# A change to a kernel

A Trainium2 kernel in raw Bass. Each change is traced through the code before it is run; then its result is given, and at the end why.

## The inputs

From the reference program:

~~~python
D_MODEL = 1024
BATCH = 1
SEQ = 2048
DEPTH = 1
GRID_W = 64
CTX_LEN = 256
RET_HEAD_DIM = 128
RET_WIDTH = D_MODEL // 2
RET_HEADS = RET_WIDTH // RET_HEAD_DIM
RET_CHUNK = 128
RET_EPS = 1e-5
ROPE_BASE = 10000.0
RWKV_HEAD_DIM = 64
RWKV_WIDTH = D_MODEL // 2
RWKV_HEADS = RWKV_WIDTH // RWKV_HEAD_DIM
DECAY_LORA = 64
ICLR_LORA = 64
GATE_LORA = 128
RWKV_EPS = 64e-5
N_EXPERTS = 16
EXPERT_FF = 1024
CAPACITY_FACTOR = 2
N_MOD = 6
NORM_EPS = 1e-6
STATE_SIZES = (RET_WIDTH, RET_WIDTH, RWKV_WIDTH, RWKV_WIDTH, DECAY_LORA, ICLR_LORA)
QUERY_SIZES = (RET_WIDTH, RET_WIDTH, RWKV_WIDTH, GATE_LORA, 2 * D_MODEL)
STATE_COLS = sum(STATE_SIZES)
IN_COLS = STATE_COLS + sum(QUERY_SIZES)
SHIFT_STATE_COLS = 2 * RWKV_WIDTH + DECAY_LORA + ICLR_LORA
SHIFT_QUERY_COLS = RWKV_WIDTH + GATE_LORA
SHIFT_COLS = SHIFT_STATE_COLS + SHIFT_QUERY_COLS
kernel_name = 'hybrid_retention_rwkv7_ecmoe_dit_layer'
_drawn_inputs = setup_inputs
def setup_inputs(seed: int = 0) -> dict:
    key = jax.random.key(seed)
    ks = iter(jax.random.split(key, 32))
    f32 = jnp.float32
    def nrm(shape, scale):
        return scale * jax.random.normal(next(ks), shape, f32)
    L, D = DEPTH, D_MODEL
    ret_init = jnp.log(-jnp.log1p(-(2.0 ** (-5.0 - jnp.arange(RET_HEADS, dtype=f32)))))
    return {
        'x': nrm((BATCH, SEQ, D), 1.0),
        'c': nrm((BATCH, D), 1.0),
        'ctx': nrm((BATCH, CTX_LEN, D), 1.0),
        'c_ctx': nrm((D,), 1.0),
        'w_mod': nrm((L, D, N_MOD * D), 0.5 * D ** -0.5),
        'b_mod': nrm((L, N_MOD * D), 0.02),
        'norm_g': 1.0 + nrm((L, 4, D), 0.05),
        'w_in': nrm((L, D, IN_COLS), D ** -0.5),
        'ret_log_decay': ret_init[None, None, :] + nrm((L, 2, RET_HEADS), 0.1),
        'ret_gn_g': 1.0 + nrm((L, RET_WIDTH), 0.05),
        'rwkv_mu': jax.random.uniform(next(ks), (L, 2, SHIFT_COLS), f32, 0.0, 0.5),
        'rwkv_k_k': 0.85 + nrm((L, RWKV_WIDTH), 0.05),
        'rwkv_k_a': 1.0 + nrm((L, RWKV_WIDTH), 0.05),
        'rwkv_r_k': nrm((L, RWKV_WIDTH), 0.1),
        'rwkv_w0': jax.random.uniform(next(ks), (L, 2, RWKV_WIDTH), f32, -6.0, 0.0),
        'rwkv_w2': nrm((L, 2, DECAY_LORA, RWKV_WIDTH), 0.5 * DECAY_LORA ** -0.5),
        'rwkv_a0': nrm((L, 2, RWKV_WIDTH), 0.1),
        'rwkv_a2': nrm((L, 2, ICLR_LORA, RWKV_WIDTH), ICLR_LORA ** -0.5),
        'rwkv_g2': nrm((L, GATE_LORA, RWKV_WIDTH), GATE_LORA ** -0.5),
        'rwkv_ln_g': 1.0 + nrm((L, RWKV_WIDTH), 0.05),
        'rwkv_ln_b': nrm((L, RWKV_WIDTH), 0.02),
        'w_br_ret': nrm((L, RET_WIDTH, D), RET_WIDTH ** -0.5),
        'w_br_rwkv': nrm((L, RWKV_WIDTH, D), RWKV_WIDTH ** -0.5),
        'w_out': nrm((L, D, D), D ** -0.5),
        'w_router': nrm((L, D, N_EXPERTS), D ** -0.5),
        'w_gate': nrm((L, N_EXPERTS, D, EXPERT_FF), D ** -0.5),
        'w_up': nrm((L, N_EXPERTS, D, EXPERT_FF), D ** -0.5),
        'w_down': nrm((L, N_EXPERTS, EXPERT_FF, D), EXPERT_FF ** -0.5),
    }
def setup_inputs(seed=0):
    import zlib
    import numpy as np
    out = dict(_drawn_inputs(seed))
    spreads = {}
    factors = {'rwkv_ln_b': 7.867, 'rwkv_a0': 3.592, 'rwkv_w2': 2.667}
    for name, (base, spread) in spreads.items():
        noise = np.random.default_rng([zlib.crc32(name.encode()), seed]).standard_normal(out[name].shape)
        drawn = base * np.exp(spread * noise) if base else spread * noise
        out[name] = jnp.asarray(drawn.astype(out[name].dtype))
    for name, factor in factors.items():
        out[name] = (out[name] * factor).astype(out[name].dtype)
    return out
~~~

## The kernel

This version passes the check below. Parts that the changes do not touch are left out, as marked.

~~~python
from contextlib import ExitStack
import numpy as np
import concourse.bass as bass
from concourse import mybir
F32 = mybir.dt.float32
F32R = mybir.dt.float32r
BF16 = mybir.dt.bfloat16
I32 = mybir.dt.int32
U32 = mybir.dt.uint32
ALU = mybir.AluOpType
ACT = mybir.ActivationFunctionType
AX = mybir.AxisListType
P = 128
D = 1024
# ... lines 15 to 17 left out
NT = TOK // P
# ... lines 19 to 21 left out
HALF = 512
# ... lines 23 to 29 left out
Z_RK, Z_RV, Z_K, Z_V, Z_WA, Z_GD, Z_RQ, Z_R, Z_RG, Z_MG = 0, 4, 8, 12, 16, 17, 18, 22, 26, 30
NZ = 46
START = 0
class Room:
# ... lines 34 to 51 left out
    def sem(self, name, start=None):
        self.sems.append((self.nc.alloc_semaphore(f"{self.tag}__{name}"), self.start if start is None else start))
# ... lines 54 to 97 left out
def rwkv_chunks(nc, T, hold):
    C, HC, NG, GH, LEV, B = P, 64, 2, 4, 5, 4
    SLABS = 2 * NT
    LAST = SLABS - 1
    with Room(nc, "rwc") as room:
        sb, sem = room.sb, room.sem
        ident = hold["ident"]
        ident2 = sb("ident2", [P, HC])
        ident2b = sb("ident2b", [P, HC], BF16)
        ones32 = sb("ones32", [P, 32])
        quad = sb("quad", [P, 2, 4, HC])
        level = sb("level", [P, 2, LEV, HC])
        first = sb("first", [P, 2, HC])
        firstb = sb("firstb", [P, 2, HC], BF16)
# ... lines 112 to 118 left out
        sg, L, D, D2, e_bk, e_rho, e_al, av, kd, bb, bon = [sb(n, [P, 4, C]) for n in (
            "sg", "L", "D", "D2", "e_bk", "e_rho", "e_al", "av", "kd", "bb", "bon")]
        AR = [sb(f"AR{u}", [P, 4, 2, C]) for u in range(B)]
        beta, kappa = [sb(n, [P, 4, C]) for n in ("beta", "kappa")]
        BK = [sb(f"BK{u}", [P, WH, 4, HC]) for u in range(B)]
        beta_t, kappa_t, v_t = [[sb(f"{n}{u}", [P, HALF]) for u in range(B)] for n in ("beta_t", "kappa_t", "v_t")]
        ATb, Tb, TTb, Xb, ErH, TTh = [sb(n, [P, NG, GH, HC], BF16) for n in ("ATb", "Tb", "TTb", "Xb", "ErH", "TTh")]
        T32, TT32, ImT, Er = [sb(n, [P, NG, GH, HC]) for n in ("T32", "TT32", "ImT", "Er")]
        Gr = [sb(f"Gr{u}", [P, NG, GH, HC]) for u in range(2)]
        R, U, yo = [[sb(f"{n}{t}", [P, 4 * WD]) for t in range(2)] for n in ("R", "U", "yo")]
        TTm = sb("TTm", [P, NG, GH, HC])
# ... lines 130 to 142 left out
        side = lambda s: slice(HC * s, HC * s + HC)
# ... lines 144 to 146 left out
        exists = lambda j: 0 <= j < SLABS
        const_in, scan_in, low_ok, zero_ok, copy_ok = [sem(n) for n in ("const_in", "scan_in", "low_ok", "zero_ok", "copy_ok")]
        lds, lws, low_in = [[sem(f"{n}{d}") for d in range(2)] for n in ("lds", "lws", "low_in")]
        N = dict(um=1, am=1, m1=2, trm=3, bonm=1, t0m=2, xm=2 * LEV, tm=2 * LEV, ttm=LEV, em=2, gm=6, vm0=1, vm1=1, rhm0=1, rhm1=1, uum0=1, uum1=1, ym0=1, ym1=1, sm0=1, sm1=1,
                 m1d=4, xb0=2, tt0=2, xd=2 * LEV, ed=2, erc=2, gd=6, hadd0=1, hadd1=1, hup0=1, hup1=1,
                 scan=1, kd1=1, dd=1, kd2=1, dd2=1, bd=1, fld=1, dld=1, betad=1, kappad=1,
                 atb=2, tbc=2 * LEV, ttc=LEV - 1, t32=2, tt32=1, sgu=1, asg=1, eal=1, erho=1, ebk=1, fex=1, trc=3, bonc=1,
                 rhc0=1, rhc1=1, uc0=1, uc1=1, yc0=1, yc1=1, al=1, rho=1, bonp=1, imt=2, tth=1, tti=1)
        S = {n: sem(n) for n in N}
# ... lines 156 to 159 left out
        def at(name, j, k=None):
            return N[name] * j + (N[name] if k is None else k) + START
# ... lines 162 to 165 left out
        def _(sp):
# ... lines 167 to 173 left out
            def load(j):
# ... lines 175 to 181 left out
                for n in names:
                    rows = T[n][:, ds(c, C)].rearrange("(q p) t -> p q t", p=P)
                    if n != "vS":
                        sp.dma_start(ld[d][n][:, :, :], rows).then_inc(lds[d], 16)
                        continue
                    sp.dma_start(ld[d][n][0:HC, :, :], rows[0:HC, :, :]).then_inc(lds[d], 16)
                    for s in range(2):
                        sp.dma_start(ld[d][n][HC:P, :, side(s)], rows[HC:P, :, side(1 - s)]).then_inc(lds[d], 16)
# ... lines 190 to 192 left out
            def store_rows(j, t):
                s = turn_of(j, t)
                sp.wait_ge(S[f"yc{t}"], at(f"yc{t}", j))
                heads = T["y"][j % 2, ds(slab_at(j) + HC * s, HC), :].rearrange("t (q e c) -> t e q c", q=4, e=2)
# ... lines 197 to 202 left out
            for s in range(2):
                sp.dma_start(first[side(s), :, :], T["first"][0:HC, :, 0:HC]).then_inc(const_in, 16)
                sp.dma_start(quad[side(s), :, :, :], T["quad"][0:HC, :, :, 0:HC]).then_inc(const_in, 16)
                sp.dma_start(level[side(s), :, :, :], T["level"][0:HC, :, 0:LEV, 0:HC]).then_inc(const_in, 16)
# ... lines 207 to 209 left out
            for h in range(SLABS + 3):
                if h + 2 < SLABS:
                    for n in ("am", "kd1", "kd2", "bd", "al", "rho", "bonp", "trm"):
                        sp.wait_ge(S[n], at(n, h))
                    load(h + 2)
                if h < SLABS:
# ... lines 216 to 220 left out
                if h == SLABS - 6:
# ... lines 222 to 227 left out
                    with nc.allow_non_contiguous_dma("decays of a head pair over the halves of the partitions, channel parameters over partitions"):
# ... lines 229 to 234 left out
            for t in range(2):
                sp.wait_ge(y_out[t], 32 * SLABS + START)
            sp.wait_ge(b_out, 16 * SLABS + START)
        @block.gpsimd
        def _(gp):
# ... lines 240 to 252 left out
            def bonus(j):
                gp.wait_ge(lds[j % 2], 16 * NLD * (j // 2 + 1) + START)
                gp.wait_ge(S["kd2"], at("kd2", j))
# ... lines 256 to 266 left out
            def residue(j, g):
# ... lines 268 to 270 left out
                gp.tensor_tensor(ImT[:, g, :, :], ident2[:, None, :].to_broadcast([P, GH, HC]), T32[:, g, :, :],
                                 ALU.subtract).then_inc(S["imt"], 1)
            def rounded_inverse(j):
# ... lines 274 to 277 left out
                gp.tensor_tensor(TTm[:, :, :, :].rearrange("p g h c -> p (g h) c"), TT32[:, :, :, :].rearrange("p g h c -> p (g h) c"),
                                 ident2[:, None, :].to_broadcast([P, NG * GH, HC]), ALU.subtract).then_inc(S["tti"], 1)
# ... lines 280 to 283 left out
            for h in range(SLABS):
# ... lines 285 to 292 left out
        def _(act):
            cp = lambda out, in_, n: act.activation(out, in_, ACT.Copy).then_inc(S[n], 1)
            def decays(j):
                act.wait_ge(S["um"], at("um", j))
                if j:
                    act.wait_ge(S["dd2"], at("dd2", j - 1))
                act.activation(sg[:, :, :], f4(PB[1]), ACT.Sigmoid).then_inc(S["sgu"], 1)
# ... lines 300 to 306 left out
            def scale_bk(j):
# ... lines 308 to 311 left out
                act.activation(e_bk[:, :, :], x1[:, :, :], ACT.Exp, scale=s1).then_inc(S["ebk"], 1)
# ... lines 313 to 322 left out
            def carry(j):
                act.wait_ge(S["fld"], at("fld", j))
                if j >= B:
                    act.wait_ge(S["hup0"], at("hup0", j - B))
                act.activation(F[j % B][:, :, :, :], fl[:, :, :, None].to_broadcast([P, 2, 4, WD]), ACT.Exp, scale=-DEC).then_inc(S["fex"], 1)
            def coupling(j, g):
                act.wait_ge(S["m1d"], at("m1d", j, 2 * g + 2))
                if j:
                    act.wait_ge(S["xm"], at("xm", j - 1))
                cp(ATb[:, g, :, :], BK[j % B][:, GH * g:GH * g + GH, 0, :], "atb")
            def turned(j, k):
                act.wait_ge(S["trm"], at("trm", j, k + 1))
                if j >= B:
                    act.wait_ge(S["sm1"], at("sm1", j - B))
                dst, src = ((v_t, TTP), (beta_t, XB[0]), (kappa_t, XB[1]))[k]
                cp(dst[j % B][:, :], src[:, :], "trc")
            def bonus(j):
                act.wait_ge(S["bonm"], at("bonm", j))
                if j:
                    act.wait_ge(b_out, 16 * j + START)
                cp(bo[:, :], XB[0][:, 0:C], "bonc")
            def copies(l, j):
                for g in range(NG):
                    if l:
                        act.wait_ge(S["tm"], at("tm", j, 2 * (l - 1) + g + 1))
                    else:
                        act.wait_ge(S["t0m"], at("t0m", j, g + 1))
                    cp(Tb[:, g, :, :], h4(TP[g]), "tbc")
                if l:
                    act.wait_ge(S["ttm"], at("ttm", j, l))
                    cp(TTb[:, :, :, :].rearrange("p g h c -> p (g h c)"), TTP[:, :], "ttc")
            def right_side(j, t):
                act.wait_ge(S[f"rhm{t}"], at(f"rhm{t}", j))
                cp(R[t][:, :], PB[t][:, 0:256], f"rhc{t}")
            def solved(j, t):
                act.wait_ge(S[f"uum{t}"], at(f"uum{t}", j))
                cp(U[t][:, :], PB[t][:, 0:256], f"uc{t}")
            def outputs(j, t):
                act.wait_ge(S[f"ym{t}"], at(f"ym{t}", j))
                if j:
                    act.wait_ge(y_out[t], 32 * j + START)
                cp(yo[t][:, :], PB[t][:, 256:512], f"yc{t}")
            def inverses(j):
                for g in range(NG):
                    act.wait_ge(S["tm"], at("tm", j, 2 * LEV - 1 + g))
                    if j:
                        act.wait_ge(S["em"], at("em", j - 1, g + 1))
                        act.wait_ge(S["imt"], at("imt", j - 1, g + 1))
                    cp(T32[:, g, :, :], h4(TP[g]), "t32")
                act.wait_ge(S["ttm"], at("ttm", j))
                if j:
                    act.wait_ge(S["gd"], at("gd", j - 1))
                    act.wait_ge(S["tth"], at("tth", j - 1))
                cp(TT32[:, :, :, :].rearrange("p g h c -> p (g h c)"), TTP[:, :], "tt32")
            decays(0)
            learning(0)
            scale_bk(0)
            scale_al(0)
            scale_rho(0)
            carry(0)
            act.wait_ge(const_in, 16 * NCONST + START)
            act.activation(ident2b[:, :], ident2[:, :], ACT.Copy).then_inc(copy_ok, 1)
            act.activation(firstb[:, :, :], first[:, :, :], ACT.Copy).then_inc(copy_ok, 1)
            for g in range(NG):
                coupling(0, g)
            for k in range(3):
                turned(0, k)
            decays(1)
            learning(1)
            bonus(0)
            copies(0, 0)
            for h in range(SLABS + 2):
                n, inverting, prepare = h + 1, h < SLABS, h + 1 < SLABS
                if exists(h - 2):
                    right_side(h - 2, 1)
                if inverting:
                    copies(1, h)
                if exists(h - 2):
                    solved(h - 2, 1)
                if prepare:
                    scale_bk(n)
                if inverting:
# ... lines 405 to 410 stand in the diff
                    copies(3, h)
                if prepare:
                    scale_rho(n)
                if exists(h - 2):
                    outputs(h - 2, 1)
                if exists(h - 1):
# ... lines 417 to 435 stand in the diff
                if h + 2 < SLABS:
                    learning(h + 2)
                if prepare:
                    bonus(n)
        @block.vector
        def _(ve):
            tt = ve.tensor_tensor
            def running(j):
                ve.wait_ge(S["sgu"], at("sgu", j))
                if j:
                    ve.wait_ge(S["dld"], at("dld", j - 1))
                ve.tensor_tensor_scan(L[:, :, :].rearrange("p q t -> p (q t)"), scanm[:, :, :].rearrange("p q t -> p (q t)"),
                                      sg[:, :, :].rearrange("p q t -> p (q t)"), 0.0, ALU.mult, ALU.add).then_inc(S["scan"], 1)
            def key1(j):
                ve.wait_ge(lds[j % 2], 16 * NLD * (j // 2 + 1) + START)
                ve.wait_ge(S["asg"], at("asg", j))
                if j:
                    ve.wait_ge(S["bonp"], at("bonp", j - 1))
                ve.scalar_tensor_tensor(kd[:, :, :], av[:, :, :], -1.0, ld[j % 2]["kka"][:, :, :], ALU.add, ALU.mult).then_inc(S["kd1"], 1)
            def centred(j):
                ve.wait_ge(S["scan"], at("scan", j))
                if j:
                    for n in ("ebk", "eal", "erho"):
                        ve.wait_ge(S[n], at(n, j - 1))
                tt(halves(D), halves(L), halves(L)[:, :, :, 31:32].to_broadcast([P, 4, 2, HC]), ALU.subtract).then_inc(S["dd"], 1)
            def key2(j):
                ve.wait_ge(S["kd1"], at("kd1", j))
                tt(kd[:, :, :], kd[:, :, :], ld[j % 2]["kS"][:, :, :], ALU.add).then_inc(S["kd2"], 1)
            def exclusive(j):
                ve.wait_ge(S["dd"], at("dd", j))
                tt(D2[:, :, :], D[:, :, :], sg[:, :, :], ALU.subtract).then_inc(S["dd2"], 1)
            def removal(j):
                ve.scalar_tensor_tensor(bb[:, :, :], av[:, :, :], -1.0, ld[j % 2]["kkn"][:, :, :], ALU.mult, ALU.mult).then_inc(S["bd"], 1)
            def carried(j):
                d = j % 2
                upto, after = halves(L)[:, :, :, 31], halves(D)[:, :, :, HC - 1]
                enter, leave = (upto, after) if d == 0 else (after, upto)
                s, o = turn_of(j, 0), turn_of(j, 1)
                if j:
                    ve.wait_ge(S["fex"], at("fex", j - 1))
                if j >= 2:
                    ve.wait_ge(S["dld"], at("dld", j - 2))
                tt(fl[:, 0, :], enter[:, :, s], dl[d][:, :], ALU.add)
# ... lines 479 to 491 stand in the diff
            def masked(j, z):
                ve.wait_ge(S["m1"], at("m1", j, z + 1))
                if j >= B:
                    ve.wait_ge(S["ym1"], at("ym1", j - B))
                for o in range(2):
                    tt(BK[j % B][:, GH * z + o:GH * z + o + 3:2, :, :].rearrange("p q k c -> p q (k c)"),
                       MB[z][o][:, :].rearrange("p (q m) -> p q m", q=2),
                       quad[:, j % 2, :, :].rearrange("p k c -> p (k c)")[:, None, :].to_broadcast([P, 2, 4 * HC]), ALU.mult).then_inc(S["m1d"], 1)
            def seeds(j, g):
                ve.wait_ge(S["atb"], at("atb", j, g + 1))
                if j:
                    ve.wait_ge(S["ttm"], at("ttm", j - 1))
                tt(Xb[:, g, :, :], ATb[:, g, :, :], firstb[:, j % 2, None, :].to_broadcast([P, GH, HC]), ALU.mult).then_inc(S["xb0"], 1)
                ve.wait_ge(S["xb0"], at("xb0", j, g + 1))
                tt(TTb[:, g, :, :], Xb[:, g, :, :], ident2b[:, None, :].to_broadcast([P, GH, HC]), ALU.add).then_inc(S["tt0"], 1)
            def levels(l, j):
                for g in range(NG):
                    ve.wait_ge(S["xm"], at("xm", j, 2 * l + g + 1))
                    tt(Xb[:, g, :, :], h4(XB[g]), level[:, j % 2, l, None, :].to_broadcast([P, GH, HC]), ALU.mult).then_inc(S["xd"], 1)
            def errors(j, g):
                ve.wait_ge(S["em"], at("em", j, g + 1))
                ve.wait_ge(S["imt"], at("imt", j, g + 1))
                tt(Er[:, g, :, :], h4(RB[g]), ImT[:, g, :, :], ALU.add).then_inc(S["ed"], 1)
            def rounded_error(j, g):
                ve.wait_ge(S["ed"], at("ed", j, g + 1))
                ve.tensor_copy(ErH[:, g, :, :], Er[:, g, :, :]).then_inc(S["erc"], 1)
            def refine(r, j, g):
                ve.wait_ge(S["gm"], at("gm", j, 2 * r + g + 1))
                if r == 2:
                    ve.wait_ge(S["tti"], at("tti", j))
                tt(Gr[j % 2][:, g, :, :], h4(RB[g]), (TTm if r == 2 else TT32)[:, g, :, :], ALU.add).then_inc(S["gd"], 1)
            def state(j, t):
                d = j % 2
                u, k = (j, 1) if t == 0 else (j + 2, 0)
                ve.wait_ge(S[f"sm{t}"], at(f"sm{t}", j))
                tt(H[d][:, :, :], EB[:, 0:256].rearrange("p (q c) -> p q c", q=4), Hb[d][:, :, :], ALU.add).then_inc(S[f"hadd{t}"], 1)
                ve.wait_ge(S["fex"], at("fex", u))
                ve.wait_ge(S[f"hadd{t}"], at(f"hadd{t}", j))
                tt(Hb[d][:, :, :], H[d][:, :, :], F[u % B][:, k, :, :], ALU.mult).then_inc(S[f"hup{t}"], 1)
            ve.wait_ge(scan_in, 16 + START)
            running(0)
            for part in (key1, centred, key2, exclusive, removal):
# ... lines 534 to 539 stand in the diff
            for z in range(2):
                masked(0, z)
            for g in range(NG):
                seeds(0, g)
            running(1)
            for h in range(SLABS + 2):
                n, inverting, prepare = h + 1, h < SLABS, h + 1 < SLABS
                if inverting:
                    levels(0, h)
                if exists(h - 1):
                    refine(1, h - 1, 0)
                    refine(1, h - 1, 1)
                if prepare:
                    centred(n)
                if inverting:
# ... lines 555 to 577 stand in the diff
                    masked(n, 0)
                if exists(h - 1):
                    state(h - 1, 0)
                if prepare:
                    masked(n, 1)
                    for g in range(NG):
                        seeds(n, g)
                if inverting:
                    for g in range(NG):
                        errors(h, g)
                        rounded_error(h, g)
                    refine(0, h, 0)
                    refine(0, h, 1)
                if h + 2 < SLABS:
                    running(h + 2)
        @block.tensor
        def _(pe):
            mm = pe.matmul
            def decays(j):
                d = j % 2
                pe.wait_ge(lws[d], 32 * (j // 2 + 1) + START)
                if j:
                    pe.wait_ge(S["asg"], at("asg", j - 1))
                if j >= 4:
                    pe.wait_ge(S["yc1"], at("yc1", j - 4))
                for q in range(4):
                    m = mm(f4(PB[1])[:, q, :], w2[:, d, q * P:q * P + P], wS[d][:, :], start=True, stop=True)
                m.then_inc(S["um"], 1)
            def learning(j):
                d = j % 2
                pe.wait_ge(S["sgu"], at("sgu", j))
                for q in range(4):
                    m = mm(f4(PB[1])[:, q, :], a2[:, d, q * P:q * P + P], aS[d][:, :], start=True, stop=True)
                m.then_inc(S["am"], 1)
            def pairs(j, z):
                u = j % B
                if z == 0:
                    for n in ("betad", "kappad", "al", "rho"):
                        pe.wait_ge(S[n], at(n, j))
                    if j:
                        pe.wait_ge(S["xd"], at("xd", j - 1))
                elif j:
                    pe.wait_ge(S["t32"], at("t32", j - 1))
                for q in (2 * z, 2 * z + 1):
                    for k, src in enumerate((beta, kappa)):
                        for e in range(2):
                            for s in range(2):
                                c = 256 * (q % 2) + 128 * k
                                m = mm(MB[z][s][side(e ^ s), c:c + 128].rearrange("p (a c) -> p a c", a=2), src[side(e), q, side(e ^ s)],
                                       AR[u][side(e), q, :, side(s)], start=True, stop=True)
                m.then_inc(S["m1"], 1)
            def turn(j, k):
                if k == 0:
                    pe.wait_ge(lds[j % 2], 16 * NLD * (j // 2 + 1) + START)
                    if j:
                        pe.wait_ge(S["tt32"], at("tt32", j - 1))
                else:
                    pe.wait_ge(S["m1d"], at("m1d", j, k))
                dst, src = ((TTP, ld[j % 2]["vS"]), (XB[0], beta), (XB[1], kappa))[k]
                for q in range(4):
                    m = pe.transpose(f4(dst)[:, q, :], src[:, q, :], ident[:, :])
                m.then_inc(S["trm"], 1)
            def bonus(j):
                pe.wait_ge(S["trc"], at("trc", j, 2))
                pe.wait_ge(S["bonp"], at("bonp", j))
                for q in range(4):
                    m = mm(XB[0][32 * q:32 * q + 32, 0:C], ones32[:, :], bon[:, q, :], start=True, stop=True, skip_group_check=True)
                m.then_inc(S["bonm"], 1)
            def inverse_seed(j):
                pe.wait_ge(S["m1d"], at("m1d", j))
                pe.wait_ge(S["trc"], at("trc", j, 1))
                for g in range(NG):
                    pe.wait_ge(S["tt0"], at("tt0", j, g + 1))
                    for h in range(GH):
                        for z in map(side, range(2)):
                            mm(h4(TP[g])[z, h, :], TTb[z, g, h, :], ident2b[z, :], start=(h == 0), stop=False, skip_group_check=True)
                    for z in map(side, range(2)):
                        m = mm(TTP[z, 256 * g:256 * g + 256], ident2b[z, :], TTb[z, g, :, :].rearrange("p h c -> p (h c)"),
                               start=(g == 0), stop=False, skip_group_check=True)
                    m.then_inc(S["t0m"], 1)
# ... lines 658 to 667 left out
            def double(l, j):
                for g in range(NG):
# ... lines 670 to 676 left out
                    for h in range(GH):
                        c = 256 * g + HC * h
                        for z in map(side, range(2)):
                            m = mm(TTP[z, c:c + HC], Xb[z, g, h, :], TTb[z, g, h, :], start=False, stop=l == LEV - 1, skip_group_check=True)
# ... lines 681 to 740 left out
            def state(j, t):
# ... lines 742 to 746 left out
                for key, val in ((kappa_t[u], v_t[u]), (beta_t[u], U[t])):
                    for q in range(4):
                        for e in range(2):
                            r = side(e ^ s)
                            m = mm(EB[side(e), part(0, q)], key[r, head(q, e)], val[r, part(0, q) if val is U[t] else head(q, e)],
                                   start=(val is not U[t] and q == 0), stop=val is U[t], skip_group_check=True)
# ... lines 753 to 762 left out
            decays(0)
# ... lines 764 to 773 left out
            decays(1)
# ... lines 775 to 777 left out
            for h in range(SLABS + 2):
                p, n, inverting, prepare = h - 1, h + 1, h < SLABS, h + 1 < SLABS
# ... lines 780 to 818 left out
                if h + 2 < SLABS:
                    decays(h + 2)
                if inverting:
                    double(4, h)
                if prepare:
# ... lines 824 to 826 left out
                if prepare:
# ... lines 828 to 831 left out
                if prepare:
# ... lines 833 to 836 left out
                if prepare:
# ... lines 838 to 840 left out
                if h + 2 < SLABS:
# ... lines 842 to 844 left out
                if prepare:
                    bonus(n)
def rwkv_mix(nc, T, hold, carry):
    NL, W, NB, NM, NS, NG, B = LAT // P, 512, LAT // 512, KT, 4, 4, 3
# ... lines 849 to 853 left out
    with Room(nc, "mix") as room:
        sb, sem = room.sb, room.sem
        ident, ln, eps = hold["ident"], carry["ln"], sb("eps", [P, 1])
        spread = carry["spread"]
        y = [carry["y0"]] + [sb(f"y{u}", [P, 2, HALF]) for u in range(1, B)]
# ... lines 859 to 865 left out
        raw = [carry["yr"], sb("yw", [P, 4, W])]
# ... lines 867 to 872 left out
        y_in = [carry["y_in"]] + [sem(f"y_in{u}") for u in range(1, B)]
        rows_in = [sem(f"rows_in{u}") for u in range(B)]
        w_in, gate_in, raw_in = carry["w_in"], [sem(f"gate_in{u}") for u in range(NG)], carry["raw_in"]
# ... lines 876 to 1109 left out
        def _(act):
# ... lines 1111 to 1124 left out
            def weighted(t):
                u = t % 2
                act.wait_ge(y_turned, t + 1 + START)
                if t == 0:
                    act.wait_ge(carry["const_in"], 48)
# ... lines 1130 to 1187 left out
        def _(pe):
            def spread_bonus(t):
                if t == 0:
                    pe.wait_ge(carry["const_in"], 48)
# ... lines 1192 to 1265 left out
def mixer_output(nc, T, top, hold):
    NL, NW = LAT // P, 6
    with Room(nc, "mxo") as room:
# ... lines 1269 to 1292 left out
        (turned, h_ok, parted, ev_ok, logged, mx_ok, sub_ok, ex_ok, den_ok, rden_ok, af_ok, ar_ok, a_turned, a_ok) = [sem(n) for n in (
            "turned", "h_ok", "parted", "ev_ok", "logged", "mx_ok", "sub_ok", "ex_ok", "den_ok", "rden_ok", "af_ok", "ar_ok", "a_turned", "a_ok")]
        wsrc = T["w_out"][0].rearrange("(k p) d -> k p d", p=P)
        msrc = T["mixT"].rearrange("(k p) t -> p k t", p=P)
        rows = lambda n: slice(n * P, (n + 1) * P)
        block = room.block()
        @block.sync
        def _(sp):
            def load_m(n):
                sp.dma_start(m[n % 2], msrc[:, :, rows(n)]).then_inc(m_in[n % 2], 16)
            def load_x(n):
                sp.dma_start(x[n % 2][:, :], T["tokens"][CTX + n * P:CTX + (n + 1) * P, :]).then_inc(x_in[n % 2], 16)
            def put(n):
                sp.wait_ge(x1_ok, n + 1 + START)
                sp.dma_start(T["x1"][rows(n), :], x1[n % 2][:, :]).then_inc(x1_out[n % 2], 16)
            def put_modulated(n):
                sp.wait_ge(xh_ok, n + 1 + START)
                sp.dma_start(T["xh"][rows(n), 0:D], xh[n % 2][:, :]).then_inc(xh_out[n % 2], 16)
# ... lines 1311 to 1344 left out
            with nc.allow_non_contiguous_dma("affinities behind the rows of the tokens"):
# ... lines 1346 to 1350 left out
        def _(act):
# ... lines 1352 to 1363 left out
            def moved(n):
                act.wait_ge(turned, n + 1 + START)
# ... lines 1366 to 1404 left out
        def _(ve):
# ... lines 1406 to 1418 left out
            for n in range(NL):
# ... lines 1420 to 1436 left out
                if n >= 2:
                    ve.wait_ge(xh_out[u], 16 * (n // 2) + START)
                    ve.wait_ge(turned, n - 1 + START)
# ... lines 1440 to 1455 left out
        def _(pe):
# ... lines 1457 to 1474 left out
            def turn(n):
# ... lines 1476 to 1480 left out
                t.then_inc(turned, 1)
# ... lines 1482 to 1516 left out
def choose(nc, T, top, first):
# ... lines 1518 to 1521 left out
    A, bits, ident, same, before, blocks, lanes, rep, slots = [top[n] for n in (
        "A", "bits", "ident", "same", "before", "blocks", "lanes", "rep", "slots")]
    raw, wh, wl, xg, offs, zero = [first[n] for n in ("raw", "wh", "wl", "xg", "offs", "zero")]
    with Room(nc, "cho") as room:
# ... lines 1526 to 1544 left out
        (cand_ok, cnt_ok, tot_ok, kept_ok, t_ok, step, summed, turned, hot_ok, found, placed, owned, zero_ok) = [sem(n) for n in (
            "cand_ok", "cnt_ok", "tot_ok", "kept_ok", "t_ok", "step", "summed", "turned", "hot_ok", "found", "placed", "owned", "zero_ok")]
# ... lines 1547 to 1573 left out
        def _(ve):
# ... lines 1575 to 1630 left out
            ve.wait_ge(turned, 1 + START)
# ... lines 1632 to 1661 left out
        def _(pe):
# ... lines 1663 to 1677 left out
            m.then_inc(turned, 1)
# ... lines 1679 to 1690 left out
def experts(nc, T, top, first):
# ... lines 1692 to 1695 left out
    with Room(nc, "exp", start=START) as room:
# ... lines 1697 to 1703 left out
        rows = [[first["tab"][:, 2 * u + t, :] for t in range(2)] for u in range(2)]
# ... lines 1705 to 1708 left out
        (made, made0, turned, x_hi, x_lo, silu_ok, hid_ok, h_turned, h_hi, h_lo, rows_ok, row0_ok,
         spent, spent_v) = [sem(n) for n in ("made", "made0", "turned",
# ... lines 1711 to 1748 left out
        def _(gp):
# ... lines 1750 to 1756 left out
            def body(u, i, n):
                gp.wait_ge(turned, n * 2 + 2 + START)
# ... lines 1759 to 1762 left out
                def scatter(half, t, landed):
                    gp.indirect_dma_start(moe[half], bass.IndirectOffsetOnAxis(offs[u][t][:, 0:1], 0), rows[u][t][:, half * W:(half + 1) * W], None,
# ... lines 1765 to 1786 left out
        def _(pe):
            def turn(t, n):
# ... lines 1789 to 1792 left out
                m.then_inc(turned, 1)
# ... lines 1794 to 1809 left out
            m.then_inc(turned, 1)
# ... lines 1811 to 1840 left out
        def _(act):
            def move(t, n, src=tp):
                act.wait_ge(turned, n * 2 + (t + 1) + START)
# ... lines 1844 to 2009 left out
def project(nc, T, ident, pick, rowmod, scale, biasT, cond, weights, tokens, channels, modulation):
# ... lines 2011 to 2014 left out
    S = len(ORDER)
# ... lines 2016 to 2045 left out
    with Room(nc, "fro", start=0) as room:
# ... lines 2047 to 2077 left out
        (const_ok, keep_ok, sums, root, recips, scaled, turned, hv_a, hv_v, hi_done, lo_done, mod_made, mod_moved, mod_added,
         late_ok, late_t, late_r, late_out, zeroed, zero_out) = [sem(n) for n in (
            "const_ok", "keep_ok", "sums", "root", "recips", "scaled", "turned", "hv_a", "hv_v", "hi_done", "lo_done", "mod_made", "mod_moved",
# ... lines 2081 to 2089 left out
        def _(sp):
            def rows_in(n):
                sp.wait_ge(turned, n - 2)
# ... lines 2093 to 2167 left out
                        gp.dma_start(tiled[kind + "S"][p, :, at:at + end - j0], y).then_inc(y_out[i % 4], 16)
# ... lines 2169 to 2200 left out
        def _(act):
# ... lines 2202 to 2209 left out
            def scale_rows(n):
                act.wait_ge(recips, n + 1)
                act.activation(xin[n % 3][:, :], xin[n % 3][:, :], ACT.Copy, scale=rs[n % 2][:, 0:1]).then_inc(scaled, 1)
            def apply(n):
                r = int(n < CT)
                act.wait_ge(turned, n + 1)
# ... lines 2216 to 2322 left out
        def _(pe):
            def turn(n):
                pe.wait_ge(scaled, n + 1)
# ... lines 2326 to 2330 left out
                t.then_inc(turned, 1)
# ... lines 2332 to 2402 left out
        def _(ve):
            def inverse(n):
                u = n % 2
                ve.wait_ge(root, n + 1)
                if n >= 2:
                    ve.wait_ge(scaled, n - 1)
                ve.reciprocal(rs[u][:, :], rt[u][:, :]).then_inc(recips, 1)
            def apply(n):
                r = int(n < CT)
                ve.wait_ge(turned, n + 1)
# ... lines 2413 to 2516 left out
def retention(nc, T, hold, carry):
    C, NB = P, 8
# ... lines 2519 to 2521 left out
    with Room(nc, "ret") as room:
# ... lines 2523 to 2558 left out
        rows = lambda z, n, c: T["zT"][z * P:(z + n) * P, c].rearrange("(q p) t -> p q t", p=P)
# ... lines 2560 to 2562 left out
        def _(sp):
            def load_v(i, c):
                sp.dma_start(vb[i % 2], rows(Z_RV, 4, c)).then_inc(v_in[i % 2], 16)
            def load_x(i, z, b):
                sp.dma_start(xb[i % 2][:, :, :], rows(z, 4, pair(b))).then_inc(x_in[i % 2], 16)
            sp.dma_start(kR[:, :, 0:CTX], rows(Z_RK, 4, slice(0, CTX))).then_inc(kc_in, 16)
# ... lines 2569 to 2587 left out
            def load_g(b):
# ... lines 2589 to 2593 left out
                sp.dma_start(vb[i % 2], rows(Z_RG, 4, pair(b))).then_inc(v_in[i % 2], 16)
# ... lines 2595 to 2597 left out
            for n in range(LAT // C):
# ... lines 2599 to 2604 left out
                if n == 11:
                    for u in range(2):
                        sp.wait_ge(y_out[u], 32 + START)
                    sp.dma_start(carry["yr"][:, :, :], T["yrT"].rearrange("(k p) t -> p k t", p=P)[:, :, 0:4 * C]).then_inc(carry["raw_in"], 16)
                    sp.dma_start(carry["y0"][:, :, :], T["y"][:, CTX:CTX + P, :].rearrange("d p c -> p d c")).then_inc(carry["y_in"], 16)
                    sp.dma_start(carry["spread"][:, :, :], T["spread"]).then_inc(carry["const_in"], 16)
                    with nc.allow_non_contiguous_dma("channel parameters over partitions"):
                        for j, name in enumerate(("rwkv_ln_g", "rwkv_ln_b")):
                            sp.dma_start(carry["ln"][:, j, :], T[name].rearrange("a (t p) -> p (a t)", p=P)).then_inc(carry["const_in"], 16)
                    sp.wait_ge(q_rot, NB + START)
                    for u in range(4):
                        sp.dma_start(hold["tab"][:, u, :], T["w_br_ret"][0][u * P:(u + 1) * P, :]).then_inc(carry["w_in"][u], 16)
# ... lines 2617 to 2714 left out
        def _(ve):
# ... lines 2716 to 2814 left out
            def scaled(n):
                u = n % 2
                ve.wait_ge(rooted, n - 1 + START)
                ve.reciprocal(rs[u][:, :], sd[u][:, :]).then_inc(rec, 1)
                ve.wait_ge(rec, n - 1 + START)
                if n >= 4:
                    ve.wait_ge(o_turned, n - 3 + START)
                for h in range(RH):
                    hn = 2 * (h % 2) + h // 2
                    ins = ve.tensor_scalar(heads(on[u][:, :])[:, h, :], heads(os[u][:, :])[:, hn, :], mv[u][:, hn, 0:1], rs[u][:, hn:hn + 1],
                                           ALU.subtract, ALU.mult)
                ins.then_inc(on_ok, 1)
# ... lines 2827 to 2829 left out
            for n in range(2, NT):
# ... lines 2831 to 2839 left out
                scaled(n)
            gate(LAST)
        @block.tensor
        def _(pe):
# ... lines 2844 to 2910 left out
            def outputs(n):
# ... lines 2912 to 2925 left out
                for q in range(2):
                    for a in range(2):
                        for x, st in ((qf[u], Rf[u][:, q * 256:(q + 1) * 256]), (qb[u], Rb[:, n, q, :])):
                            for j in range(2):
                                r = slice(64 * j, 64 * j + 64)
                                m = mm(out(q, j), x[r, (2 * q + a) * C:(2 * q + a + 1) * C], st[r, a * RD:(a + 1) * RD], start=False,
                                       stop=(a == 1 and x is qb[u]), skip_group_check=True)
# ... lines 2933 to 2959 left out
def tile_order():
# ... lines 2961 to 2963 left out
    turned = ctx[0:4] + [ctx[5], ctx[4], (Z_GD, "gd", 0, ACT.Copy)] + ctx[6:9] + [(Z_R + p, "r", p, ACT.Copy) for p in range(4)]
# ... lines 2965 to 2967 left out
    for i in range(46):
        if i % 3 == 1 and nt < 14:
            rest.append(turned[nt])
# ... lines 2971 to 2997 left out
    out.update(quad=quad, level=level, first=first)
# ... lines 2999 to 3046 left out
def build(nc, arrays):
# ... lines 3048 to 3053 left out
    with Room(nc, "hold", start=0) as room:
# ... lines 3055 to 3059 left out
        with Room(nc, "carry", start=0) as part:
            carry = {"yr": part.sb("yr", [P, 4, 512]), "y0": part.sb("y0", [P, 2, HALF]), "y_in": part.sem("y_in"), "raw_in": part.sem("raw_in"),
                     "w_in": [part.sem(f"w_in{u}") for u in range(4)], "spread": part.sb("spread", [2 * WH, 4, P]), "ln": part.sb("ln", [P, 2, 4]),
                     "const_in": part.sem("const_in")}
            retention(nc, T, hold, carry)
            rwkv_mix(nc, T, hold, carry)
# ... lines 3066 to 3077 left out
~~~

## The check

Each version is built for the chip and then run in the instruction-level simulator with its race detector on. The run must end, and the outputs must be finite and agree with the reference within bounds. A version can fail by a data race, a semaphore race, a deadlock, NaN or inf, wrong values, a read of memory that it has not written, or a refusal by the build. The simulator fills memory that was never written with NaN and refuses most reads of bytes that still belong to an earlier tile.

## Change 1, to the kernel above

~~~diff
--- before.py
+++ after.py
@@ -405,6 +405,7 @@
                     copies(2, h)
                 if prepare:
                     scale_al(n)
+                    carry(n)
                 if exists(h - 1):
                     right_side(h - 1, 0)
                 if inverting:
@@ -417,19 +418,18 @@
                     solved(h - 1, 0)
                 if inverting:
                     copies(4, h)
-                if prepare:
-                    carry(n)
+                if h + 2 < SLABS:
+                    decays(h + 2)
                 if inverting:
                     inverses(h)
                 if prepare:
                     coupling(n, 0)
                 if exists(h - 1):
                     outputs(h - 1, 0)
-                if h + 2 < SLABS:
-                    decays(h + 2)
                 if prepare:
+                    turned(n, 0)
                     coupling(n, 1)
-                    for k in range(3):
+                    for k in range(1, 3):
                         turned(n, k)
                 if prepare:
                     copies(0, n)
@@ -479,13 +479,16 @@
                 tt(fl[:, 1, :], enter[:, :, o], leave[:, :, s], ALU.add).then_inc(S["fld"], 1)
                 ve.wait_ge(S["fld"], at("fld", j))
                 ve.tensor_copy(dl[d][:, :], leave[:, :, o]).then_inc(S["dld"], 1)
-            def scaled(j):
+            def scaled_lower(j):
                 ve.wait_ge(S["ebk"], at("ebk", j))
                 ve.wait_ge(S["bd"], at("bd", j))
                 if j:
                     ve.wait_ge(S["trm"], at("trm", j - 1))
+                tt(beta[0:HC, :, :], bb[0:HC, :, :], e_bk[0:HC, :, :], ALU.mult)
+            def scaled(j):
                 for out, rows, signal in ((beta, bb, "betad"), (kappa, kd, "kappad")):
-                    tt(out[0:HC, :, :], rows[0:HC, :, :], e_bk[0:HC, :, :], ALU.mult)
+                    if out is kappa:
+                        tt(out[0:HC, :, :], rows[0:HC, :, :], e_bk[0:HC, :, :], ALU.mult)
                     for s in range(2):
                         ins = tt(out[HC:P, :, side(s)], rows[HC:P, :, side(1 - s)], e_bk[HC:P, :, side(1 - s)], ALU.mult)
                     ins.then_inc(S[signal], 1)
@@ -534,6 +537,7 @@
                 part(0)
             ve.wait_ge(zero_ok, 1 + START)
             carried(0)
+            scaled_lower(0)
             scaled(0)
             ve.wait_ge(const_in, 16 * NCONST + START)
             ve.wait_ge(copy_ok, 2 + START)
@@ -555,23 +559,25 @@
                     levels(1, h)
                 if prepare:
                     exclusive(n)
+                    carried(n)
                 if exists(h - 1):
                     refine(2, h - 1, 0)
                     refine(2, h - 1, 1)
                 if prepare:
                     key1(n)
+                    removal(n)
                 if inverting:
                     levels(2, h)
                 if prepare:
                     key2(n)
                 if exists(h - 2) and exists(h):
                     state(h - 2, 1)
+                if prepare:
+                    scaled_lower(n)
                 if inverting:
                     levels(3, h)
                 if prepare:
-                    removal(n)
                     scaled(n)
-                    carried(n)
                 if inverting:
                     levels(4, h)
                 if prepare:
~~~

### Trace

1. Inventory. Hunk 1 (scalar): `carry(n)` moves up behind `scale_al(n)` (reads `fl`, writes `F[n % 4]`, `fld`, `fex`, `hup0`). Hunk 2 (scalar): `decays(h + 2)` moves ahead of `inverses(h)` (`PB[1]`, `sg`, `um`, `sgu`); `turned(n, 0)` moves ahead of `coupling(n, 1)` (`TTP`, `v_t`, `trm`, `trc`). Hunk 3 (vector): the lower half of `beta` gets its own function, which takes the waits on `ebk`, `bd`, `trm`. Hunk 4: `scaled_lower(0)` precedes `scaled(0)`. Hunk 5: `carried(n)` moves behind `exclusive(n)`, `removal(n)` behind `key1(n)` and so before `key2(n)`; `scaled_lower(n)` precedes `levels(3, h)`.

2. Can early `carry(n)` block? It waits `fld` for n. The vector queue issues `centred(n)`, `levels(1, h)`, `exclusive(n)`, `carried(n)`. `carried(n)` needs `fex` of n-1 = h, given by `carry(h)` one trip earlier, and `dld` of n-2. At h=0, n=1: `fex` 1 comes from the prologue `carry(0)`. `levels(1, 0)` needs level-1 products, whose printed scalar feed `copies(1, 0)` is already past. No cycle in printed lines.

3. `F` reuse: n=4 writes `F[0]`, waiting `hup0` of slab 0. `state(0, 0)` ran on the vector at h=1; trip h=3 needs it. The other reader, `state(j, 1)` with u=j+2, for u=4 is slab 2, reading the new value after `fex` at 4. For u=5, the old `F[1]` serves u=1, which no `state(j, 1)` reads. For n=6, old u=2 is read by `state(0, 1)` at h=2, before `state(2, 0)` at h=3. The `hup0` wait covers both.

4. `carried(n)` inputs: `D` is covered by `ve.wait_ge(S["dd"], at("dd", j))` in `exclusive`, and `L` by the `scan` wait in `centred`. `running(h + 2)` still finds `dld` of h+1. Closed.

5. `decays(h + 2)` on scalar waits `um` and `dd2` of h+1. The tensor engine issues its `decays(h + 2)` before `double(4, h)`, after `yc1` of h-2, and `outputs(h - 2, 1)` is earlier on scalar. `asg` of h+1 comes from the preceding trip. `sg` readers `running(h+1)` and `exclusive(h+1)` are behind `dd2`. No fault; lines 780 to 818 are left out.

6. `turned(n, 0)` waits the first `trm`; `turn(n, 0)` needs `tt32` of h, issued in `inverses(h)` before it. Its place relative to `pairs` is in left-out lines, but no printed wait of `turn(n, 0)` or `pairs` asks for the second `atb`. No cycle is shown.

7. `beta` overwritten early: `trm` for n-1 covers its transposes, and `masked(n-1, 1)` already waited both `m1`. `e_bk` and `bb` are covered by `ebk` and `bd`. The last `betad` increment is later on the same in-order queue, so it also covers the lower half.

8. Which wait covered `kd` for kappa? `key2` does `tt(kd..., kd..., ld...kS, ALU.add)` with `kd2`; `scaled` reads `kd` and never waits `kd2`. Before, `removal(n)` came after `key2(n)`, so the `bd` wait meant `key2` had completed too. In the prologue the order is still `key2, exclusive, removal`, so slab 0 stays covered.

9. Slab 1, h=0: the vector issues `key1(1)`, `removal(1)` (`bd`=2), `levels(2, 0)`, `key2(1)` (`kd2`=2). `state(h - 2, 1)` is skipped since -2 does not exist. `scaled_lower(1)` waits `bd`>=2, now earlier than `key2`; `ebk` and `trm` of slab 0 do not depend on `kd2`. `levels(3, 0)` waits `xm` 7 and 8, products that go back to `Xb` from `levels(2, 0)`, again before `key2`. Then `scaled(1)` has no wait and reads `kd`.

10. Another route? Scalar waits before `copies(3, 0)` involve `dd2`, `fld`, not `kd2`. Pool's `bonus(1)` waits `kd2`, but its `bonp` is not awaited on the vector before this. Lines of `double` and the scale functions are left out, yet none has a data reason to wait for `kd`. h=1 is alike. At h=2, `state(0, 1)` runs after `key2(3)` and waits its own `hadd1`, closing it from there on.

11. Do intervening instructions order it? The Trainium skill's VectorE page says the DRAIN does not make a same-engine read-after-write safe; a semaphore does, and one intervening operation removed the staleness measured. So values may be right, but semaphore ordering is absent. The code waits even at distance: `centred` waits `scan` although `levels(0, h)` stands between.

12. Forecast: hunks 1 and 2 hold on the printed lines. The fault met first is the vector reading `kd` for kappa of slab 1 with no wait reaching `key2(1)`, present on every schedule. The race detector should report a data race; the remaining doubt is whether it accepts in-order distance on one engine.

Verdict before the run: it fails with a data race (chance of passing: 23 in 100).

### Result

The version failed with a data race.

~~~text
RaceCondition: Single-core race (core 0)
READ(rwc__kd) without proper synchronization with prior op WRITE(rwc__kd) which is DVE instruction #688, but this READ is only synchronized with DVE instructions through #687.
Prior Instruction I-15279 : DVE TensorTensor wait:S[rwc__kd1]>=2 out=[dt.float32@rwc__kd_set:[[512, 128], [1, 512]]] in=[dt.float32@rwc__kd_set:[[512, 128], [1, 512]], dt.float32@rwc__kS1_set:[[512, 128], [1, 512]]] op=AluOpType.add  update:S[rwc__kd2]++1
Current Instruction I-15290 : DVE TensorTensor out=[dt.float32@rwc__kappa_set:[[512, 64], [1, 512]]] in=[dt.float32@rwc__kd_set:[[512, 64], [1, 512]], dt.float32@rwc__e_bk_set:[[512, 64], [1, 512]]] op=AluOpType.mult 
~~~

## Trying a fix

Steps 8 and 9 found this: #688, waiting `S[rwc__kd1]>=2`, is `key2(1)`; the current instruction is lower-half `kappa` in `scaled(1)`. The vector is synchronized only through #687. A `kd2` wait belongs before `kappa`; `beta` needs none.

~~~diff
--- before.py
+++ after.py
@@ -489,4 +489,5 @@
                 for out, rows, signal in ((beta, bb, "betad"), (kappa, kd, "kappad")):
                     if out is kappa:
+                        ve.wait_ge(S["kd2"], at("kd2", j))
                         tt(out[0:HC, :, :], rows[0:HC, :, :], e_bk[0:HC, :, :], ALU.mult)
                     for s in range(2):
~~~

Every `kappa` product, lower and upper, now follows a wait for `kd2` of its own slab, and `key2(j)` stands earlier on the same queue, so the wait cannot form a cycle. It adds no increment, changes no count and takes no space. The remaining risk is a second fault hidden behind this one in the moved scalar or vector work, where many waits are left out; the printed orders look sound. Chance of passing: 87 in 100.

The patched version passed the check.

The run confirms that the `kd2` wait cures the fault while both moves, `removal(n)` and `scaled_lower(n)`, stay; the patched version was not run on a chip. The wait gives up no part of the change; it stands before kappa and holds back kappa and whatever follows it on the Vector queue. It is redundant at slab 0 and from slab 3 on. Putting `removal(n)` back behind `key2(n)` would also restore the order, but takes back that move. No run tested a hunk alone.

## Why change 1 failed

The rule comes from the message: a Vector read of a Vector result must be synchronised through the instruction that wrote it, and a place further back in the same queue does not count. Before the change `removal(n)` followed `key2(n)`, so the wait on `bd` covered `kd` as well.

On a chip harm is unlikely, though not run. Five Vector operations stand between the pair: one in `scaled_lower`, two in `levels(3, 0)`, two for the upper half of beta. The Trainium skill's VectorE page says a same-engine read-after-write without a semaphore can be stale, but that one intervening operation removed the staleness it measured.

The trace in hindsight. The forecast was right. Steps 8 and 9 decided it, and their counts hold: `bd` 2, `kd2` 2, `xm` 7 and 8. Step 10 rightly finds that the `hadd1` wait of `state(0, 1)` covers `kd` from h=2 on.

The result settles the doubt of steps 11 and 12: distance on the in-order queue does not satisfy this checker. Step 9's source for the products behind `xm` 7 and 8, step 10's claim about scalar waits and `double`, and parts of steps 5 and 6 rested on left-out lines. The message bears out that no such line reached `key2(1)`, and the patched version, with the moves of steps 5 and 6 in place, passed.

To carry over. When a Vector instruction that raises a semaphore is moved ahead of another on the same queue, list every reader that relied on that semaphore to cover the other's result. Check the first trips separately, where a conditional block such as `state(h - 2, 1)` does not yet supply a wait.
